# A change to a kernel

A Trainium2 kernel in raw Bass. Each change is traced through the code before it is run; then its result is given, and at the end why.

## The inputs

From the reference program:

~~~python
D_MODEL = 1024
BATCH = 1
SEQ = 256
DEPTH = 2
DEC_BATCH = 1
DEC_SEQ = 256
PAST_LEN = 128
GRID_W = 64
D_FF = 2816
N_EVEN = (DEPTH + 1) // 2
N_ODD = DEPTH // 2
EPS = 1e-6
POOL_WIDTH = D_MODEL // 2
POOL_GROUPS = 4
POOL_GROUP_W = POOL_WIDTH // POOL_GROUPS
POOL_WINDOWS = (2, 4, 8, 16)
HYENA_WIDTH = D_MODEL // 2
HYENA_BANDS = 16
HYENA_EMB = 1 + 2 * HYENA_BANDS
HYENA_FILTER_HIDDEN = 64
HYENA_SHORT = 3
HYENA_MOD_SHIFT = 0.05
HYENA_DECAY_TARGET = 1e-2
HYENA_FAST_DECAY_PCT = 0.3
HYENA_SLOW_DECAY_PCT = 1.5
AB_IN = POOL_WIDTH + 3 * HYENA_WIDTH
AB_OUT = POOL_WIDTH + HYENA_WIDTH
N_HEADS = 16
HEAD_DIM = D_MODEL // N_HEADS
NA_MAX_ROWS = 8
NA_COLS = 16
kernel_name = "hybrid_pool_hyena_natten_encoder"
~~~

The reference program's inputs, by name, type and shape:

~~~text
x_prompt: float32 [1, 256, 1024]
x_sample: float32 [1, 256, 1024]
norm_g: float32 [2, 3, 1024]
ffn_w_gate: float32 [2, 2, 1024, 2816]
ffn_w_up: float32 [2, 2, 1024, 2816]
ffn_w_down: float32 [2, 2, 2816, 1024]
w_in_ab: float32 [1, 1024, 2048]
pool_w: float32 [1, 4, 128, 128]
pool_scale: float32 [1, 512]
short_w: float32 [1, 3, 1536]
short_b: float32 [1, 1536]
filt_w1: float32 [1, 33, 64]
filt_b1: float32 [1, 64]
filt_w2: float32 [1, 64, 64]
filt_b2: float32 [1, 64]
filt_w3: float32 [1, 64, 64]
filt_b3: float32 [1, 64]
filt_freq: float32 [1, 64]
filt_w_out: float32 [1, 64, 1024]
filt_deltas: float32 [1, 1024]
hyena_bias: float32 [1, 512]
w_out_ab: float32 [1, 1024, 1024]
w_qkv: float32 [1, 1024, 3072]
q_norm_g: float32 [1, 64]
k_norm_g: float32 [1, 64]
rpb: float32 [1, 16, 15, 31]
w_o: float32 [1, 1024, 1024]
~~~

## The kernel

This version passes the check below. Parts that the changes do not touch are left out, as marked.

~~~python
from contextlib import ExitStack
import numpy as np
import concourse.bass as bass
from concourse import mybir
F32 = mybir.dt.float32
F32R = mybir.dt.float32r
ACT = mybir.ActivationFunctionType
ALU = mybir.AluOpType
AX = mybir.AxisListType
P = 128
D = 1024
KD = D // P
# ... lines 13 to 53 left out
    def unit(self, i, j):
        return self.unit0 + self.per * i + j
# ... lines 56 to 112 left out
    def unit(self, step, n):
        return self.unit0 + step.block0 + n
# ... lines 115 to 119 left out
    unit, group, uses, set_uses, set_downs = 0, 0, [0] * 4, [0] * RAW_SETS, [0] * RAW_SETS
    for n, ph in enumerate(phases):
        ph.unit0, ph.group0, ph.uses0 = unit, group, list(uses)
# ... lines 123 to 133 left out
        ph.before = phases[n - 1] if n else None
        ph.next = phases[n + 1] if n + 1 < len(phases) else None
    return phases
def build_trunk(nc, a, y_prompt, y_sample):
# ... lines 138 to 145 left out
    with ExitStack() as ctx:
# ... lines 147 to 215 left out
        (wh2, wl2, qt, kt, vt, sqq, sqk, vs, qh, ql, kh, kl, braw, bmask, sc, pt, oh, ol, rsum, nmax, rq,
         rk) = region([
# ... lines 218 to 222 left out
            ("rq", [P, TT, 2]), ("rk", [P, TOK])])
# ... lines 224 to 252 left out
        s_mm, s_used, mx_done, exp_done, rs_done, p_done = (sem("s_mm"), sem("s_used"), sem("mx_done"), sem("exp_done"),
                                                            sem("rs_done"), sem("p_done"))
        t_mm, t_done, oh_done, ol_done = sem("t_mm"), sem("t_done"), sem("oh_done"), sem("ol_done")
        sqq_done, sqk_done, heads_done = sem("sqq_done"), sem("sqk_done"), sem("heads_done")
        q_mean, q_std, rq_done, k_mean, k_std, rk_done = (sem("q_mean"), sem("q_std"), sem("rq_done"), sem("k_mean"),
# ... lines 258 to 413 left out
        def phase_loop(eng, ph, body, after_first=None, first=0):
# ... lines 415 to 424 left out
        def _(act):
# ... lines 426 to 622 left out
            def attention(p, projects, attends, last):
# ... lines 624 to 669 left out
                if projects:
# ... lines 671 to 676 left out
                    act.activation(rq[:, :, :], bank[3][:, 0:2 * TT].rearrange("p (t h) -> p t h", t=TT), ACT.Sqrt,
                                   bias=cst[:, C_EPS:C_EPS + 1]).then_inc(q_std, 1)
# ... lines 679 to 740 left out
        def _(dve):
# ... lines 742 to 783 left out
            def norm_factor(norm):
                dve.wait_ge(std_done, norm + 1)
                dve.reciprocal(rbc[:, :], rbc[:, :]).then_inc(rbc_done, 1)
# ... lines 787 to 1065 left out
                                    gate(st)
                            if n == (3 if st.first else 2) and (ph.before or st.t):
                                if late:
                                    even_low(ph.steps[0])
                                    gate(st)
                                factor(st)
                                if filter_of(st) is not None:
                                    filter_layer(filter_of(st))
                            if n == 3 and (ph.before or st.t):
                                hidden(st)
                        else:
                            if n < 2 and prev.kind == "up" and prev.odd:
                                if n == 0:
                                    odd_low(prev, False)
                                    results(st, 0)
                                else:
                                    odd_low(prev, True)
                                    results(st, 1)
                            else:
                                results(st, n)
                            if n == 5 and st.ends and FFN_NEXT[st.ffn] is not None:
                                part_low(FFN_NEXT[st.ffn], st.d[0])
                            if n == 6 and st.ends and FFN_NEXT[st.ffn] is not None:
                                add_squares(FFN_NEXT[st.ffn], st.d[0], 0)
                        if ph.before is None and v in opening:
                            for d in opening[v]:
                                add_squares(0, d, d % 2)
                if ph.next:
                    last = ph.steps[-1]
                    part_low(FFN_NEXT[last.ffn], last.d[1])
                    split_low(dve, ph.next, 0, 1)
                    add_squares(FFN_NEXT[last.ffn], last.d[1], 1)
            opening = {1: (2, 3), 2: (4, 5), 3: (6, 7)}
            for d in range(KD):
                part_low(0, d)
                if d == 0:
                    block_low(dve, phases[0], 0)
                if d == 3:
                    block_low(dve, phases[0], 1)
            block_low(dve, phases[0], 2)
            block_low(dve, phases[0], 3)
            add_squares(0, 0, 0)
            add_squares(0, 1, 1)
            def attention(p, projects, attends, last):
                ph = by["qkv"]
                def maxima(h):
                    s, a_ = h // 2, h % 2
                    n = 4 * (p - 1) + h
                    dve.wait_ge(s_mm, n + 1)
                    for t in range(2):
                        dve.scalar_tensor_tensor(out=sc[:, h, t, :], in0=bank[4 + h % 2][:, t * SEQ:(t + 1) * SEQ],
                                                 scalar=rq[:, 2 * s + t, a_:a_ + 1],
                                                 in1=bmask[:, a_, (2 - 2 * t) * GRID_W:(6 - 2 * t) * GRID_W],
                                                 op0=ALU.mult, op1=ALU.add).then_inc(s_used, 1)
                    dve.wait_ge(s_used, 2 * (n + 1) + SCORE_CREDIT)
                    dve.tensor_reduce(nmax[:, h % 2, :], sc[:, h, :, :], AX.X, ALU.max, negate=True)\
                       .then_inc(mx_done, 1)
                def normalise(h):
                    n = 4 * (p - 1) + h
                    dve.wait_ge(exp_done, 2 * n + 2)
                    dve.reciprocal(rsum[:, h % 2, :], rsum[:, h % 2, :]).then_inc(rs_done, 1)
                    dve.wait_ge(rs_done, n + 1)
                    for t in range(2):
                        dve.tensor_scalar(sc[:, h, t, :], sc[:, h, t, :], rsum[:, h % 2, t:t + 1], None,
                                          ALU.mult).then_inc(p_done, 1)
                if projects:
                    if attends:
                        dve.wait_ge(ql_done, p)
                        scaled(ph, p, 0, qt[:, :], 0)
                    split_low(dve, *ahead(ph, p, 0, last))
                    if not attends:
                        dve.wait_ge(f_mm, 1)
                        for h in range(2):
                            for g in range(2):
                                dve.memset(heads[h * HD:(h + 1) * HD, g * HD:(g + 1) * HD], 1.0 / HD if g == h else 0.0)\
                                   .then_inc(heads_done, 1)
                        norm_factor(NORM_OF["qkv"])
                        scaled(ph, p, 0, qt[:, :], 0)
                        sums_cleared(NORM_OF["qkv"])
                if attends:
# ... lines 1146 to 1151 stand in the diff
                    normalise(1)
                if projects:
                    if attends:
                        dve.wait_ge(kl_done, p)
                    scaled(ph, p, 1, kt[:, :], 1)
                    split_low(dve, *ahead(ph, p, 1, last))
                if attends:
                    maxima(2)
                    maxima(3)
                    normalise(2)
                    normalise(3)
                if projects:
                    dve.wait_ge(k_std, p + 1)
                    dve.reciprocal(rk[:, 0:SEQ], rk[:, 0:SEQ]).then_inc(rk_done, 1)
# ... lines 1166 to 1177 stand in the diff
                    dve.tensor_tensor(ol[:, bass.ds(p - 1, 1), :], bank[7][:, :],
                                      oh[:, bass.ds(p - 1, 1), :].bitcast(F32), ALU.subtract).then_inc(ol_done, 1)
            def main_body(ph):
                def body(i, last):
                    for j in range(ph.per):
                        if last and ph.next:
                            evacuate(ph, i, j)
                        if not early(ph, i, j + 2):
                            split_low(dve, *ahead(ph, i, j, last))
                        if ph.name == "w_o" and isinstance(i, int) and i == 0 and j < 2:
                            if j == 1:
                                evacuate(ph, i, 0)
                                evacuate(ph, i, 1)
                        elif ph.name in NORM_OF and isinstance(i, int) and i == 0 and j < 2:
                            if j == 0:
                                norm_factor(NORM_OF[ph.name])
                            else:
                                evacuate(ph, i, 0)
                                evacuate(ph, i, 1)
                                sums_cleared(NORM_OF[ph.name])
                        elif not last or not ph.next:
                            evacuate(ph, i, j)
                return body
            for ph in phases:
                if ph.name == "w_in":
                    dve.wait_ge(pad_done, 1)
                if isinstance(ph, Run):
                    ffn_run(ph)
                    continue
                if ph.name == "qkv":
                    attention(0, True, False, False)
                    with dve.Fori(1, PAIRS - 1) as p:
                        attention(p, True, True, False)
                    attention(PAIRS - 1, True, True, True)
                    attention(PAIRS, False, True, False)
                    continue
                if ph.name == "w_in":
                    w_in_run(ph)
                else:
                    phase_loop(dve, ph, main_body(ph))
        @block.tensor
        def _(pe):
            def three(out, w, k, b, hi, lo, at, start, stop, between=None):
                pe.matmul(out, wh[w][:, k, :], hi[:, at, :], start=start, stop=False)
                if between:
                    pe.wait_ge(*between)
                pe.matmul(out, wh[w][:, k, :], lo[:, at, :], start=False, stop=False)
                return pe.matmul(out, wl[w][:, k, :], hi[:, at, :], start=False, stop=stop)
            def bank_read(ph, i, j):
                at_start = isinstance(i, int) and i == 0 and j < 2
                if ph.name == "w_o" and at_start and j == 0:
                    return evac, ph.group0 + EVAC_CREDIT
                if ph.name == "qkv":
                    look = 1 if j or at_start else 2 if isinstance(i, int) and i == 1 else 0
                    if j == 2 and isinstance(i, int) and i == 0:
                        look = 3
                else:
                    look = 1 if at_start else 2 if ph.name == "w_o" and j == 2 else 3
                return evac, ph.group(i, j) - look + EVAC_CREDIT
            def unit(ph, i, j, waits=None, hooks={}, ks=None, order=None):
                w = split_place(ph, i, j)[0]
                hi, lo = (ah, al) if ph.name == "w_out" else (oh, ol) if ph.name == "w_o" else (xh, xl)
                b = unit_bank(ph, i, j)
                order = order or range(ph.kt)
                ks = ks or order
                if ks[0] == order[0]:
                    pe.wait_ge(low, ph.unit(i, j) + 1 + LOW_CREDIT)
                if ks[0] == order[0] and (ph.name == "qkv" or isinstance(i, int) and i == 0 and j == 0):
                    pe.wait_ge(*bank_read(ph, i, j))
                after = None
                if ph.name != "qkv":
                    after = bank_read(ph, i + (j + 1) // ph.per, (j + 1) % ph.per)
                for k in ks:
                    if k in hooks:
                        hooks[k]()
                    if waits and waits[k]:
                        pe.wait_ge(*waits[k])
                    last = three(bank[b][:, :], w, k, b, hi, lo, k, start=k == order[0], stop=k == order[-1],
                                 between=after if k == order[-1] else None)
                if ks[-1] == order[-1]:
                    last.then_inc(unit_done, 1)
# ... lines 1259 to 1323 left out
            def w_in_run(ph):
# ... lines 1325 to 1379 left out
                unit(ph, 0, 1, hooks={1: lambda: norm_mean(norm)})
                unit(ph, 0, 2, hooks={4: filters})
                unit(ph, 0, 3)
                for i in range(1, KH):
                    if i == 1:
                        unit(ph, 1, 0)
                        unit(ph, 1, 1, hooks={7: filter_frequencies})
                        unit(ph, 1, 2, hooks={2: lambda: turn_u(0), 5: lambda: frequencies(0), 6: lambda: pool_mm(0)})
                    else:
                        unit(ph, i, 0, hooks={} if i == 2 else {4: lambda: inverse(i - 2)})
                        unit(ph, i, 1, hooks={**({3: lambda: inverse(0)} if i == 2 else {}), 5: lambda: pool_mm(i - 1)})
                        unit(ph, i, 2)
                    last = {7: lambda: inverse(KH - 2)} if i == KH - 1 else {}
                    unit(ph, i, 3, hooks={1: lambda: turn_u(i), 4 + (i < KH - 1): lambda: frequencies(i), **last})
# ... lines 1394 to 1396 left out
                unit(ph, 0, 0, waits=parts, ks=order[:5], order=order, hooks={order[1]: lambda: pool_mm(KH - 1)})
                unit(ph, 0, 1, ks=order[:5], order=order, hooks={order[4]: lambda: inverse(KH - 1)})
                for j in range(2):
                    unit(ph, 0, j, waits=parts, ks=order[5:], order=order)
            def attention(p, projects, attends, last_one):
# ... lines 1402 to 1404 left out
                    pe.wait_ge(s_used, 2 * n + SCORE_CREDIT)
                    for t in range(2):
                        at = s * SEQ + t * P
                        for a_ in range(2):
                            rows, out = slice(a_ * HD, (a_ + 1) * HD), bank[4 + a_][:, t * SEQ:(t + 1) * SEQ]
                            keys = slice(s * SEQ, (s + 1) * SEQ)
                            pe.matmul(out, qh[rows, at:at + P], kh[rows, keys], start=True, stop=False)
                            pe.matmul(out, qh[rows, at:at + P], kl[rows, keys], start=False, stop=False)
                            last = pe.matmul(out, ql[rows, at:at + P], kh[rows, keys], start=False, stop=True)
                    last.then_inc(s_mm, 2)
                def turn(h):
                    n = 4 * (p - 1) + h
                    pe.wait_ge(p_done, 2 * n + 2)
                    pe.wait_ge(t_done, n - 1 + TURN_CREDIT)
                    for k in range(2):
                        for t in range(2):
                            last = pe.transpose(bank[2 if h % 2 else 6][:, k * SEQ + t * P:k * SEQ + (t + 1) * P],
                                                sc[:, h, t, k * P:(k + 1) * P], ident)
                    last.then_inc(t_mm, 1)
                def values(pair, h):
                    s, a_ = h // 2, h % 2
                    n = 4 * pair + h
                    pe.wait_ge(t_done, n + 1 + TURN_CREDIT)
                    for k in range(2):
                        last = pe.matmul(bank[7][a_ * HD:(a_ + 1) * HD, s * SEQ:(s + 1) * SEQ],
                                         vs[:, 2 * s + k, a_ * HD:(a_ + 1) * HD], pt[:, h % 2, k, :],
                                         start=(k == 0), stop=(k == 1))
                    last.then_inc(pv_mm, 1)
                def key_mean():
                    pe.wait_ge(sqk_done, p + 1)
                    pe.wait_ge(heads_done, 4)
                    if attends:
                        pe.wait_ge(vs_done, p)
                    pe.matmul(bank[3][:, :], heads[:, :], sqk[:, :], start=True, stop=True).then_inc(k_mean, 1)
                def query_mean():
                    pe.wait_ge(sqq_done, p + 1)
                    pe.wait_ge(k_std, p + 1)
                    for t in range(TT):
                        last = pe.matmul(bank[3][:, 2 * t:2 * t + 2], sqq[:, t * P:(t + 1) * P],
                                         cst[:, C_HEAD:C_HEAD + 2], start=True, stop=True)
                    last.then_inc(q_mean, 1)
                def turn_values():
                    pe.wait_ge(evac, by["qkv"].group(p - 1, 2) + 1 + EVAC_CREDIT)
                    pe.wait_ge(q_std, p)
                    for t in range(TT):
                        last = pe.transpose(bank[3][:, t * P:(t + 1) * P], vt[:, t * P:(t + 1) * P], ident)
                    last.then_inc(v_mm, 1)
                def first_scores():
                    pe.wait_ge(kl_done, p)
                    pe.wait_ge(ql_done, p)
                    scores(0)
                def second_scores():
                    turn(0)
                    turn(1)
                    scores(1)
                def first_values():
                    pe.wait_ge(vs_done, p)
                    pe.wait_ge(ol_done, p - 1 + OUT_CREDIT)
                    values(p - 1, 0)
                    values(p - 1, 1)
                def second_values(pair):
                    values(pair, 2)
                    values(pair, 3)
                def leftovers():
                    turn_values()
                    if not isinstance(p, int) or p > 1:
                        second_values(p - 2)
                if not projects:
                    ph, ks = by["w_o"], range(KD - 1)
                    parts = [(ol_done, k + 1 + OUT_CREDIT) for k in range(KD)]
                    unit(ph, 0, 0, waits=parts, ks=ks, hooks={1: leftovers, 2: first_scores})
                    pe.wait_ge(evac, ph.group0 - 1 + EVAC_CREDIT)
                    unit(ph, 0, 1, ks=ks, hooks={1: lambda: scores(1), 4: lambda: (turn(0), turn(1))})
                    pe.wait_ge(vs_done, PAIRS)
                    unit(ph, 0, 2, ks=range(6), hooks={0: first_values, 2: lambda: (turn(2), turn(3)),
                                                               4: lambda: second_values(p - 1)})
                    for j in range(2):
                        unit(ph, 0, j, waits=parts, ks=[KD - 1])
                    unit(ph, 0, 2, waits=parts, ks=range(6, KD))
                    return
# ... lines 1485 to 1496 stand in the diff
                name = ph.name
                if name == "qkv":
                    attention(0, True, False, False)
                    attention(1, True, True, False)
                    with pe.Fori(2, PAIRS) as p:
                        attention(p, True, True, False)
                    continue
                if isinstance(ph, Run):
                    ffn_run(ph)
                    continue
                if name == "w_in":
                    w_in_run(ph)
                    continue
                if name == "w_o":
                    attention(PAIRS, False, True, False)
                for j in range(3 if name == "w_o" else 2, ph.per):
                    unit(ph, 0, j)
                with pe.Fori(1, ph.iters) as i:
                    for j in range(ph.per):
                        unit(ph, i, j)
        @block.gpsimd
        def _(pool):
            def onto(st, dst, src, landed):
                pool.dma_start(weights(st, dst)[:, 0, :], weights(st, src)[:, 0, :], accum_op=ALU.add).then_inc(landed, 16)
            of = lambda st, buf: weights(st, buf)[:, 0, :]
            def first_sums(st):
                for half in range(2):
                    pool.wait_ge(step_in[st.set][half], 16 * st.loads)
                if not st.by_transfer:
                    pool.tensor_tensor(of(st, B_S1), of(st, B_A21), of(st, B_A22), ALU.add).then_inc(sums, 1)
                    pool.wait_ge(sums, SUMS * st.number + 1)
                    pool.tensor_tensor(of(st, B_S2), of(st, B_S1), of(st, B_A11), ALU.add).then_inc(sums, 1)
                    pool.wait_ge(sums, SUMS * st.number + 2)
                    pool.tensor_tensor(of(st, B_S4), of(st, B_A12), of(st, B_S2), ALU.add).then_inc(sums, 1)
                    pool.tensor_tensor(of(st, B_S3), of(st, B_A11), of(st, B_A21), ALU.add).then_inc(sums, 1)
                    return
                pool.wait_ge(copy_in[st.set], 32 * st.copies)
                onto(st, B_S1, B_A22, sum_s1)
                onto(st, B_S3, B_A11, sum_s3)
            def second_sums(st):
                if not st.by_transfer:
                    return
                pool.wait_ge(sum_s1, 16 * (st.number + 1))
                onto(st, B_S2, B_S1, sum_s2)
                pool.wait_ge(sum_s2, 16 * (st.number + 1))
                onto(st, B_S4, B_S2, sum_s4)
            def ffn_run(ph):
                downs = [st for st in ph.steps if st.kind == "down"]
                for n, st in enumerate(downs):
                    if st.pair == 0:
                        first_sums(st)
                    second_sums(st)
                    if st.pair + 1 < KD // 2:
                        first_sums(downs[n + 1])
            ffn_run(by["run0"])
            ph = by["w_in"]
            pool.wait_ge(unit_done, ph.unit0 + UNIT_CREDIT)
            pool.memset(ppad[:, :, :, :], 0.0).then_inc(pad_done, 1)
            pool.wait_ge(mix_in, 16 * 7)
            step = 0
            for i in range(KH):
                g = KH - 1 - i
                if i:
                    pool.wait_ge(pooled, i)
                pool.wait_ge(evac, ph.group(i, 2) + 1 + EVAC_CREDIT)
                src, lo, hi = ppad[:, g, :, :], 0, PROW
                for n in range(g + 1):
                    back, ahead_ = (1, 0) if n == 0 else (2 ** (n - 1), 2 ** (n - 1))
                    lo, hi = lo + back, hi - ahead_
                    dst = win[n % 2]
                    pool.tensor_tensor(dst[:, :, lo:hi], src[:, :, lo - back:hi - back], src[:, :, lo + ahead_:hi + ahead_],
                                       ALU.add).then_inc(win_step, 1)
                    step += 1
                    pool.wait_ge(win_step, step)
                    src = dst
                mid = src[:, :, PAD:PAD + SEQ]
                inside = ppad[:, g, :, PAD:PAD + SEQ]
                pool.tensor_tensor(mid, mid, icnt[:, g:g + 1, :].to_broadcast([P, NSEQ, SEQ]), ALU.mult)\
                    .then_inc(win_step, 1)
                step += 1
# ... lines 1577 to 1643 left out
    given.update(constants(), v_params=parameter_rows(given))
# ... lines 1645 to 1658 left out
~~~

## The check

Each version is built for the chip and then run in the instruction-level simulator with its race detector on. The run must end, and the outputs must be finite and agree with the reference within bounds. A version can fail by a data race, a semaphore race, a deadlock, NaN or inf, wrong values, a read of memory that it has not written, or a refusal by the build. The simulator fills memory that was never written with NaN and refuses most reads of bytes that still belong to an earlier tile.

## Change 1, to the kernel above

~~~diff
--- before.py
+++ after.py
@@ -1146,6 +1146,7 @@
                     if not projects:
                         split_low(dve, by["w_o"], 0, 2)
                     dve.wait_ge(mask_done, p)
+                    dve.wait_ge(rq_done, p)
                     maxima(0)
                     maxima(1)
                     normalise(0)
@@ -1166,12 +1167,12 @@
                     if attends:
                         dve.wait_ge(v_mm, p)
                     scaled(ph, p, 2, vt[:, :], unit_bank(ph, p, 2))
-                    dve.wait_ge(q_std, p + 1)
-                    dve.reciprocal(rq[:, :, :], rq[:, :, :]).then_inc(rq_done, 1)
                     dve.reciprocal(rk[:, SEQ:TOK], rk[:, SEQ:TOK]).then_inc(rk_done, 1)
                     dve.wait_ge(rk_done, 2 * (p + 1))
                     dve.scalar_tensor_tensor(out=kt[:, :], in0=kt[:, :], scalar=gqk[:, 0:1], in1=rk[:, :],
                                              op0=ALU.mult, op1=ALU.mult).then_inc(kn_done, 1)
+                    dve.wait_ge(q_std, p + 1)
+                    dve.reciprocal(rq[:, :, :], rq[:, :, :]).then_inc(rq_done, 1)
                     split_low(dve, *ahead(ph, p, 2, last))
                 if attends:
                     dve.wait_ge(oh_done, p)
@@ -1485,12 +1486,14 @@
                 if not attends:
                     unit(ph, 0, 0, waits=[(xl_done, chunk_base(4) + k + 1) for k in range(KD)])
                     unit(ph, 0, 1, hooks={1: lambda: norm_mean(4)})
-                    unit(ph, 0, 2, hooks={5: key_mean, 7: query_mean})
+                    unit(ph, 0, 2, hooks={5: key_mean})
+                    query_mean()
                     return
                 unit(ph, p, 0, hooks={2: leftovers})
                 first_scores()
                 unit(ph, p, 1)
-                unit(ph, p, 2, hooks={1: second_scores, 4: first_values, 5: key_mean, 7: query_mean})
+                unit(ph, p, 2, hooks={1: second_scores, 5: lambda: (first_values(), key_mean())})
+                query_mean()
                 turn(2)
                 turn(3)
             for ph in phases:
~~~

### Trace

1. Hunks.
 - DVE, before `maxima(0)`: adds `dve.wait_ge(rq_done, p)`.
 - DVE, end of projection: `wait_ge(q_std, p + 1)` and the in-place reciprocal of `rq` move below the second `rk` reciprocal and the `kt` multiply that raises `kn_done`.
 - PE, p=0: `query_mean` (bank 3, `sqq`, `q_mean`) leaves hook 7 of unit 2 and follows the unit.
 - PE, p>=1: the same move; `first_values` (bank 7, `pt`, `vs`) goes from hook 4 to hook 5, just ahead of `key_mean`.

2. Can the new wait be met? `rq_done` rises once per projecting call, on DVE itself. Calls p=0..p-1 have raised it p times on entry to call p: p=1 needs 1 from call 0, p=2 needs 2, and the last call, p=PAIRS with `projects` False, needs PAIRS from calls 0..PAIRS-1. All increments precede the wait on the same queue and depend on nothing after it, so the count is reachable. It also orders the scalar `rq[:, 2 * s + t, a_:a_ + 1]` after its writer; the Trainium skill's Vector page warns that a same-engine read-after-write wants exactly such a wait.

3. Does the second `rk` reciprocal lose a guard? It reads `rk[:, SEQ:TOK]`, and `q_std` no longer precedes it. The first half sits behind `dve.wait_ge(k_std, p + 1)`. The ScalarE line that fills `rk` is left out. The count is one `k_std` per call, however: `query_mean` also waits `k_std, p + 1` before it overwrites bank 3, which `key_mean` wrote over all 512 columns. If that level marked only half of the root, the passing kernel would overwrite the other half unread. The level covers both halves.

4. `kn_done` may now rise before `q_std`. What did `q_std` order besides `rq`? Consumers of normalised `kt` rewrite `kh`/`kl`, which `scores(1)` for pair p-1 reads. On PE, `scores(1)` is in hook 1 of unit 2 and `key_mean` in hook 5. Matmuls complete in program order, and DVE has passed `k_std, p + 1`, which follows `k_mean`. DVE has also run `maxima(3)`, behind `s_mm`. Both chains hold without `q_std`.

5. Is `rq` overwritten too early? ScalarE's root for call p follows `q_mean`, now later than before. The readers of the old `rq` are `maxima(0..3)` of call p. The matmuls of `key_mean` lie before `query_mean` on PE, but do they follow `maxima(3)`? The `sqk` they read comes from `kt` scaled before `maxima(2)`, so not by that path. `turn(2)` follows too, so it gives no order either. ScalarE's own exponentials follow `mx_done`, which follows `s_used`; their place relative to the root is in left-out lines. The diff only delays `q_mean`, and leaves both the maxima and ScalarE's order alone, so no edge there is removed.

6. Bank 3: `key_mean` waits `vs_done, p`; `query_mean` waits `k_std, p + 1`; `turn_values` in the next call waits `q_std, p`. The sequence transposes, key mean, query mean stays strict. Unit 2 cannot accumulate in bank 3, since `key_mean` already writes there with `start=True` in the middle of that unit.

7. Deadlock, middle trip p=2. PE: unit 2 with turns 0 and 1, then at k=5 `vs_done` 2, `ol_done` 1 plus credit, `t_done`, then `key_mean`. The old order met the same waits before `key_mean`. After k=5 the unit has no wait, as `after` is None for qkv. `query_mean` needs `sqq_done` 3 and `k_std` 3, neither needing anything later on PE. DVE finishes the maxima and normalises, takes `k_std`, scales v after `unit_done`, raises `kn_done`, then takes `q_std` 3, whose matmul stands ahead of `turn(2)`. If ScalarE wants `kn_done` after the query root, as the old DVE order forced, the root needs only `q_mean`; no cycle forms.

8. Does holding DVE at `q_std` starve PE? The following `split_low(dve, *ahead(ph, p, 2, last))` feeds a later call's unit, and PE reaches `query_mean` first. For p=0 the same reasoning holds, with no value matmuls.

9. `first_values` at hook 5: `values` writes bank 7 only after `ol_done`, and `pt[:, h % 2]` is refilled only through `turn(2)`, `turn(3)`, still later on PE. The lambda runs immediately inside `unit`, so `p` is the right one. `sqq` is rewritten only after the next `qt`, which DVE scales after its `q_std` wait.

10. Nothing found breaks. The riskiest access is the unguarded-looking `rk[:, SEQ:TOK]` reciprocal, closed by `dve.wait_ge(k_std, p + 1)`; the remaining doubt is ScalarE's unseen order. A pass is forecast.

Verdict before the run: it passes the check (chance of passing: 90 in 100).

### Result

The version passed the check. It also gave the right result on a Trainium2 chip.

## Why change 1 passed

A near version failed with a data race:

~~~text
RaceCondition: Single-core race (core 0)
READ(rq) without proper synchronization with prior op WRITE(rq) which is DVE instruction #1430, but this READ is only synchronized with DVE instructions through #1429.
Prior Instruction I-6876 : DVE Reciprocal wait:S[q_std]>=1 out=[dt.float32@rq_set:[[8, 128], [1, 8]]] in=[dt.float32@rq_set:[[8, 128], [1, 8]]]  update:S[rq_done]++1
[cut]
~~~

From that version to this one:

~~~diff
--- before.py
+++ after.py
@@ -1147,4 +1147,5 @@
                         split_low(dve, by["w_o"], 0, 2)
                     dve.wait_ge(mask_done, p)
+                    dve.wait_ge(rq_done, p)
                     maxima(0)
                     maxima(1)
~~~

The fragile place is `rq`. `maxima` reads it as a scalar operand, `scalar=rq[:, 2 * s + t, a_:a_ + 1]`, and the previous call's reciprocal on the same engine writes it.

In the kernel before change 1 that reciprocal stood ahead of the second `rk` reciprocal. DVE then waited with `dve.wait_ge(rk_done, 2 * (p + 1))`, a count that a later DVE instruction raises, so the wait covered `rq` too. Change 1 puts the `rq` reciprocal after that wait and after the `kt` multiply, so the old cover is gone.

The near version differs only by lacking `dve.wait_ge(rq_done, p)`. Its message names the writer, DVE #1430, waiting for `S[q_std]>=1`, hence call 0, and says the read is ordered only through #1429. The reader is likely the `scalar_tensor_tensor` of call 1's `maxima(0)`; #1429 is likely the `kt` multiply that raises `kn_done`.

The added wait needs p, and calls 0 to p-1 have raised exactly p, so it orders the read and cannot hang.

The rule comes from the message and from the Trainium skill's Vector page: DVE's drain does not make a same-engine read-after-write safe. That page also says one intervening DVE op removed the stale read, so what the near version does on a chip is not shown here.

The trace in hindsight. Step 2 decided it: it counted `rq_done` and saw that the wait orders the scalar read after its writer. It did not say what had covered the pair before, the `rk_done` wait that the reciprocal moved past.

Step 10 misjudges the risk: "The riskiest access is the unguarded-looking `rk[:, SEQ:TOK]` reciprocal". The near version's race is on `rq`, and `dve.wait_ge(rq_done, p)` closes it.

Step 3 argues from a false ground. It says that `query_mean` would overwrite the other half of what `key_mean` wrote in bank 3, but `query_mean` writes only `bank[3][:, 2 * t:2 * t + 2]`, the first 2 * TT columns, and these lie in the first half. So its "The level covers both halves" does not follow from an overwrite of the other half; that the second `rk` reciprocal is still ordered after ScalarE's write is shown by the pass.

Recounted, the other numbers stand. Steps 3, 4, 5, 7 and 9 lean on left-out ScalarE lines, step 7 also on the left-out body of `scaled`, and step 8 on that of `ahead`. The pass settles the doubt about ScalarE's order for the simulated run, and the chip run gave the right result.

To carry over. When a write is moved below a wait on its own engine, check whether that wait also ordered the write before a later same-engine read; if it did, the read needs a wait that covers the write in its new place, or an explicit drain; here it is a wait on the write's own semaphore, with a count that earlier calls reach.
